# A change to a kernel

A Trainium2 kernel in raw Bass. Each change is traced through the code before it is run; then its result is given, and at the end why.

## The inputs

From the reference program:

~~~python
D_MODEL = 2048
BATCH = 1
SEQ = 256
DEPTH = 1
DEC_BATCH = 8
DEC_SEQ = 8
PAST_LEN = 2048
PAGE_SIZE = 128
A_WIDTH = D_MODEL // 4
A_GROUPS = 4
A_DIM = A_WIDTH // A_GROUPS
CHUNK = 128
B_WIDTH = D_MODEL // 2
B_HEAD_DIM = 64
B_HEADS = B_WIDTH // B_HEAD_DIM
M_WIDTH = D_MODEL // 4
M_HEADS = 4
M_HEAD_DIM = M_WIDTH // M_HEADS
N_MEM = 256
DILATIONS = ((128, 1), (512, 4), (2048, 16))
WINDOW_MAX = 2048
N_BUCKETS = 32
MAX_DISTANCE = 2048
N_GROUPS = 4
EXPERTS_PER_GROUP = 8
N_EXPERTS = N_GROUPS * EXPERTS_PER_GROUP
TOP_K = 2
EXPERT_FF = D_MODEL // 8
IN_COLS = 2 * A_WIDTH + 3 * B_WIDTH + M_WIDTH
EPS = 1e-6
kernel_name = "hybrid_gmlp_dilated_memory_hmoe_step"
_drawn_inputs = setup_inputs
def setup_inputs(seed: int = 0) -> dict:
    key = jax.random.key(seed)
    ks = jax.random.split(key, 32)
    f32 = jnp.float32
    def nrm(k, shape, scale=1.0):
        return jax.random.normal(k, shape, f32) * scale
    def gain(k, shape):
        return 1.0 + 0.01 * jax.random.normal(k, shape, f32)
    wb = min(WINDOW_MAX, PAST_LEN)
    dsc = D_MODEL ** -0.5
    return {
        "x_prompt": nrm(ks[0], (BATCH, SEQ, D_MODEL)),
        "x_sample": nrm(ks[1], (DEC_BATCH, DEC_SEQ, D_MODEL)),
        "mem_prompt": nrm(ks[2], (BATCH, N_MEM, D_MODEL)),
        "cache_win_k": nrm(ks[3], (DEPTH, DEC_BATCH, wb, B_HEADS, B_HEAD_DIM)),
        "cache_win_v": nrm(ks[4], (DEPTH, DEC_BATCH, wb, B_HEADS, B_HEAD_DIM)),
        "cache_mem_k": nrm(ks[5], (DEPTH, DEC_BATCH, N_MEM, M_HEADS, M_HEAD_DIM)),
        "cache_mem_v": nrm(ks[6], (DEPTH, DEC_BATCH, N_MEM, M_HEADS, M_HEAD_DIM)),
        "rel_bias": nrm(ks[7], (N_BUCKETS, B_HEADS), 0.2),
        "g_mix": gain(ks[8], (DEPTH, D_MODEL)),
        "w_in": nrm(ks[9], (DEPTH, D_MODEL, IN_COLS), dsc),
        "g_av": gain(ks[10], (DEPTH, A_GROUPS, A_DIM)),
        "w_s": nrm(ks[11], (DEPTH, A_GROUPS, CHUNK, CHUNK), CHUNK ** -0.5),
        "b_s": nrm(ks[12], (DEPTH, A_GROUPS, CHUNK), 0.1),
        "g_qb": gain(ks[13], (DEPTH, B_HEAD_DIM)),
        "g_kb": gain(ks[14], (DEPTH, B_HEAD_DIM)),
        "g_qm": gain(ks[15], (DEPTH, M_HEAD_DIM)),
        "g_km": gain(ks[16], (DEPTH, M_HEAD_DIM)),
        "g_mem": gain(ks[17], (DEPTH, D_MODEL)),
        "w_mem_kv": nrm(ks[18], (DEPTH, D_MODEL, 2 * M_WIDTH), dsc),
        "w_out": nrm(ks[19], (DEPTH, D_MODEL, D_MODEL), dsc),
        "g_ffn": gain(ks[20], (DEPTH, D_MODEL)),
        "w_router_group": nrm(ks[21], (DEPTH, D_MODEL, N_GROUPS), dsc),
        "w_router_expert": nrm(ks[22], (DEPTH, N_GROUPS, D_MODEL, EXPERTS_PER_GROUP), dsc),
        "w_gate": nrm(ks[23], (DEPTH, N_EXPERTS, D_MODEL, EXPERT_FF), dsc),
        "w_up": nrm(ks[24], (DEPTH, N_EXPERTS, D_MODEL, EXPERT_FF), dsc),
        "w_down": nrm(ks[25], (DEPTH, N_EXPERTS, EXPERT_FF, D_MODEL), EXPERT_FF ** -0.5),
    }
def setup_inputs(seed=0):
    import zlib
    import numpy as np
    out = dict(_drawn_inputs(seed))
    spreads = {}
    factors = {'g_mix': 3.21,
     'g_av': 4.063,
     'g_qb': 8.0,
     'g_kb': 5.852,
     'g_qm': 8.0,
     'g_km': 5.476,
     'g_mem': 5.628}
    for name, (base, spread) in spreads.items():
        noise = np.random.default_rng([zlib.crc32(name.encode()), seed]).standard_normal(out[name].shape)
        drawn = base * np.exp(spread * noise) if base else spread * noise
        out[name] = __import__('jax').numpy.asarray(drawn.astype(out[name].dtype))
    for name, factor in factors.items():
        out[name] = (out[name] * factor).astype(out[name].dtype)
    return out
~~~

## The kernel

This version passes the check below. Parts that the changes do not touch are left out, as marked.

~~~python
import math
from contextlib import ExitStack
import numpy as np
import concourse.bass as bass
from concourse import mybir
F32 = mybir.dt.float32
U32 = mybir.dt.uint32
I32 = mybir.dt.int32
ALU = mybir.AluOpType
ACT = mybir.ActivationFunctionType
X = mybir.AxisListType.X
ds = bass.ds
P = 128
D = 2048
KT = D // P
# ... lines 16 to 18 left out
ROWS = [(0, 128), (128, 128), (256, 64)]
H, DH = 16, 64
HP = H // 2
# ... lines 22 to 24 left out
EPS = 1e-6
NEG = -1e30
COLS = 512
QTR = 4
K4 = KT // QTR
SLOTS_W = 3
HALF = COLS // 2
NCHUNK = 9
X_V, X_QM, X_VA, X_U = (2, 5), 6, 7, 8
HOME = (0, 1, 2, 0, 1, 3, 0, 1, 2)
Z_QK, Z_KQ, Z_V, Z_QM, Z_VA, Z_U = 0, 1, (2, 3), 0, 1, 2
H2 = HP // 2
UNITS_M, UNITS_X = 4 * QTR, NCHUNK * QTR * 3
# ... lines 38 to 48 stand in the diff
    for n, at in enumerate(START):
        if at <= s < at + 7:
            return n, s - at
    return None, None
KEYS_A, KEYS_B = 512, 768
KEYS = KEYS_A + KEYS_B
VT = KEYS // P
NKEY = KEYS + NSAMPLE
DIST0 = PAST + NQ - 1
TABLE = 2560
# ... lines 59 to 86 left out
def hybrid_step(nc, x_rows, mem_rows, x_t, mem_t, w_proj, w_o, kc, vc, mkc, mvc, cst_d, gv_d,
                relb_d, onehot_d, w_gu, w_dn, mst_d, o_y, o_k, o_v, o_va, o_mk, o_mv,
                bias_d, bias_q_d):
    with ExitStack() as ctx:
# ... lines 91 to 96 left out
        stat = sb("stat", [P, 256])
# ... lines 98 to 100 left out
        ps = ctx.enter_context(nc.psum_tensor("ps", [P, 8, 512], F32))
# ... lines 102 to 117 left out
        A_KV = A_T + 4 * 2 * HALF
# ... lines 119 to 122 left out
        A_Y = 27648
        A_H = A_Y + KT * NT
        A_Z = A_H
        A_N2 = A_H + 3 * D
        A_SC = A_N2
# ... lines 128 to 133 left out
        A_S = A_N2 + 3 * D
# ... lines 135 to 148 left out
        xst = area(A_KV + 4096, 2, D)
        mk = area(A_SP, 2, COLS)
        table = area(A_SC, TABLE)[0:H, :]
        onehot = area(A_Y + 1280, TABLE)[0:33, :]
        relb = area(A_Y + 1280 + TABLE, H)[0:33, :]
# ... lines 154 to 177 left out
        fresh = area(A_S + D + 512, 4, HALF)
# ... lines 179 to 184 left out
        def down(u):
            return area(A_R[slot(u)], 2, D)
        hres = area(A_H, 3, D)
        yres = area(A_N2, 3, D)
# ... lines 189 to 192 left out
        squares = area(A_S + D, COLS)
        y4 = area(A_S + D, D)
        assert A_S + 2 * D == ARENA and A_N2 + 2 * PIECE == A_S + D
# ... lines 196 to 206 left out
        actT = field(stat, 184, 2, SLOTS)
# ... lines 208 to 225 left out
        R0 = A_S + D
# ... lines 227 to 254 left out
        assert NMORE * 32 <= 848 and 1452 + NMORE + 96 <= D
        s_gain, s_cst, s_gv, s_relb = sem("s_gain"), sem("s_cst"), sem("s_gv"), sem("s_relb")
        s_xst = [sem(f"s_xst{i}") for i in range(2)]
# ... lines 258 to 263 left out
        w_mixed, mix_used, first_copied, products_added = sem("w_mixed"), sem("mix_used"), sem("first_copied"), sem("products_added")
        mem_mixed, x_mixed, y_mixed = sem("mem_mixed"), sem("x_mixed"), sem("y_mixed")
        dv, po = sem("dv"), sem("po")
        dset, mem_scaled, xt_scaled, sumsq, ms_ready, rs_ready = sem("dset"), sem("mem_scaled"), sem("xt_scaled"), sem("sumsq"), sem("ms_ready"), sem("rs_ready")
        tab_mm, tab_cp, tab_out, rows_out = sem("tab_mm"), sem("tab_cp"), sem("tab_out"), sem("rows_out")
# ... lines 269 to 296 left out
        NORM_X, NORM_MEM = 0, 3
        st_rs = stat[:, 8:16]
        st_n = stat[:, 16:64]
        st_nr = stat[:, 64:112]
        st_m = stat[:, 112:124]
        st_l = stat[:, 124:136]
        st_r = stat[:, 136:148]
        st_hq = stat[:, 160:172]
        st_h = stat[:, 148:151]
        st_part, st_sums = stat[:, 176:179], stat[:, 180:183]
        PART = (slice(0, 512), slice(512, 1024), slice(1024, NKEY))
        st_hr = stat[:, 152:155]
# ... lines 309 to 322 left out
        def _(sp):
# ... lines 324 to 340 left out
            for n in range(2):
                sp.dma_start(xst[:, n], mem_rows[n * P:(n + 1) * P, :]).then_inc(s_xst[n], 16)
# ... lines 343 to 347 left out
                k = slice(q * K4, (q + 1) * K4)
                sp.dma_start(xT[:, k], x_t[:, k]).then_inc(s_xt[q], 16)
            sp.wait_ge(unit_done, 4)
            weights(4)
            x_columns(0)
            sp.wait_ge(unit_done, 6)
            weights(5)
            def x_tile(n):
                r0, m = ROWS[n]
                sp.wait_ge(sumsq, n + 1)
# ... lines 358 to 376 stand in the diff
                sp.dma_start(bias_p[p % 2], bass.AP(tensor=bias_d.tensor, offset=p * 2 * TABLE + DIST0 - 255,
                                                    ap=[[1, P], [TABLE, 2], [1, 256]])).then_inc(bp_loaded[p % 2], 16)
            def sample_bias(f):
                for j in range(2):
                    rows = bias_q_d[64 * f:64 * f + 64]
                    sp.dma_start(bias_s[64 * j:64 * j + 64, 0:PAST], rows[:, 0:PAST]).then_inc(bs_loaded[f], 16)
                    sp.dma_start(bias_s[64 * j:64 * j + 64, PAST + 56:PAST + 64], rows[:, PAST:PAST + NQ]).then_inc(bs_loaded[f], 16)
            def keys(n, j):
                if n:
                    sp.wait_ge(spv_mm, 3 * n - 2 + j)
                a = HP * sum(KEYS_P[:j])
                sp.dma_start(kp[j], kc[n, :, a:a + HP * KEYS_P[j]]).then_inc(kv_loaded[j], 16)
            def values(n, j):
                sp.wait_ge(s_mm, 3 * n + j + 1)
                a = HP * sum(KEYS_P[:j])
                sp.dma_start(vp[j], vc[n, :, a:a + HP * KEYS_P[j]]).then_inc(kv_loaded[j], 16)
            for s in range(UNITS_X):
                if s % 3 == 2:
# ... lines 395 to 409 stand in the diff
                if n is not None and i >= 4 and n + 1 < NUNIT:
                    keys(n + 1, i - 4)
                for p, at in enumerate(PAIR_AT[:-2]):
                    if s == at + 2:
                        window_bias(p + 2)
                if s == START[3] + 3:
                    sp.wait_ge(s_used, 12)
                    sample_bias(1)
                if s == START[7] + 4:
# ... lines 419 to 437 left out
            for n, (r0, m) in enumerate(ROWS):
# ... lines 439 to 482 left out
            for t, (r0, m) in enumerate(ROWS):
# ... lines 484 to 491 left out
        def _(pe):
            mm, tr = nc.tensor.matmul, nc.tensor.transpose
            def unit(i, bank, t, src, kq, first, final):
                pe.wait_ge(w_loaded[i % SLOTS_W], w_count(i))
                r0, m = ROWS[t]
                for k in range(K4):
                    kt = kq * K4 + k
                    last = mm(ps[:, bank + t, :], src[:, kt, r0:r0 + m], wring[:, i % SLOTS_W, k, :],
                              start=first and k == 0, stop=final and k == K4 - 1)
                last.then_inc(unit_done, 1)
            def small_unit(i, bank, col, src, kq, first, final):
                pe.wait_ge(w_loaded[i % SLOTS_W], w_count(i))
                for k in range(K4):
                    kt = kq * K4 + k
                    for j in range(2):
                        last = mm(ps[64 * j:64 * j + 64, bank, col:col + HALF], src[:, kt, NPROMPT:NT],
# ... lines 508 to 510 left out
            def product(v, j, left, right, first, opens, final):
                for a in range(2):
                    last = mm(psum[:, regions(v)[j - 1]], left[a], right[:, a], start=first and opens and a == 0,
# ... lines 514 to 541 left out
            for k in range(K4):
                pe.wait_ge(w_first[k], 16)
                pe.wait_ge(mem_scaled, k + 1)
                for t in range(2):
                    last = mm(ps[:, t, :], memT[:, k, t * P:(t + 1) * P], wring[:, 0, k, :], start=k == 0, stop=False)
                    if k == K4 - 1:
                        last.then_inc(unit_done, 1)
            for i in range(1, 2 * QTR):
                if i < QTR:
                    pe.wait_ge(mem_scaled, K4 + i)
                    for t in range(2):
                        unit(i, 0, t, memT, i, False, i == QTR - 1)
                else:
# ... lines 555 to 569 stand in the diff
                kind, w = n // 4, n % 4
                pe.wait_ge(normed, (1, 2, 3, 4, 5, 6)[kind])
                if n == 0:
                    pe.wait_ge(z_ready, 4)
                if n == 12:
                    pe.wait_ge(y_used, 4)
                if n == 20:
                    pe.wait_ge(y_used, 8)
                if n >= 2:
                    pe.wait_ge(tr_used, n - 1)
                for t, (r0, m) in enumerate(ROWS[:2] if kind == 0 else ROWS):
# ... lines 581 to 584 left out
                    if kind in (1, 3) and m == P:
                        last = mm(ps[:, 3 + n % 2, r0:r0 + m], src, c("flip"), start=True, stop=True)
# ... lines 587 to 589 left out
            def pair_scores(p):
# ... lines 591 to 595 left out
                mm(ps[:, 3, 0:128], qT[lo, hp, 0:128], kT[lo, hp, 0:128], start=True, stop=True)
                mm(ps[:, 4, 0:128], qT[hi, hp, 0:128], kT[hi, hp, 0:128], start=True, stop=True)
                mm(ps[:, 3, 128:384], qT[lo, hp, 128:256], kT[lo, hp, 0:256], start=True, stop=True).then_inc(sc_mm, 1)
                mm(ps[:, 4, 128:384], qT[hi, hp, 128:256], kT[hi, hp, 0:256], start=True, stop=True).then_inc(sc_mm, 1)
            def pair_turn(p):
                pe.wait_ge(sc_read, 2 * p + 2)
                for k in range(2):
                    pe.wait_ge(p_ready, 2 * p + k + 1)
                    for a in range(0, 384, 128):
                        last = mm(ps[:, 3 + k, a:a + 128], sc_p[k][:, a:a + 128], c("flip"), start=True, stop=True)
                    last.then_inc(pt_mm, 1)
            def pair_values(p):
# ... lines 608 to 614 left out
                mm(ps[lo, 3, 0:256], v(0, 0), sc_p[0][:, 0:256], start=True, stop=False, skip_group_check=True)
                mm(ps[hi, 3, 0:256], v(1, 0), sc_p[1][:, 0:256], start=True, stop=False, skip_group_check=True)
                mm(ps[lo, 3, 128:256], v(0, 1), sc_p[0][:, 256:384], start=False, stop=True, skip_group_check=True)
                mm(ps[hi, 3, 128:256], v(1, 1), sc_p[1][:, 256:384], start=False, stop=True, skip_group_check=True).then_inc(pv_mm, 1)
            def mhead_scores(g):
                if g == 0:
                    pe.wait_ge(tr_used, 24)
                else:
                    pe.wait_ge(sc_read, H + g)
                mm(ps[:, 3, 0:256], qmT[:, g, 0:128], mkT[:, g, :], start=True, stop=True)
                mm(ps[:, 3, 256:512], qmT[:, g, 128:256], mkT[:, g, :], start=True, stop=True).then_inc(sc_mm, 1)
            def mhead_turn(g):
                pe.wait_ge(p_ready, H + g + 1)
# ... lines 628 to 633 left out
            def mhead_values(g):
                pe.wait_ge(pt_ready, H + g + 1)
                pt = sc_p[g % 3]
                mm(ps[:, 4, 0:256], mv[:, 0, g * DG:(g + 1) * DG], pt[:, 0:256], start=True, stop=False)
                mm(ps[:, 4, 0:256], mv[:, 1, g * DG:(g + 1) * DG], pt[:, 256:512], start=False, stop=True).then_inc(pv_mm, 1)
            def qk(n, j):
# ... lines 640 to 649 left out
                for half in range(2):
                    for g in range(4):
                        e = 2 * g + half
                        last = mm(ps[32 * g:32 * g + 32, 6, 0:w], qpad[:, e * 128 + 32 * g:e * 128 + 32 * g + 32],
                                  kp[j][:, e, :], start=half == 0, stop=half == 1)
                if j == 2:
                    for half in range(2):
                        for g in range(4):
                            e = 2 * g + half
                            last = mm(ps[32 * g:32 * g + 32, 6, w:w + NSAMPLE], qpad[:, e * 128 + 32 * g:e * 128 + 32 * g + 32],
# ... lines 660 to 668 left out
            def pv(n, j):
# ... lines 670 to 675 left out
                for t in range(4 * j, min(4 * j + 4, 11)):
                    for g in range(4):
# ... lines 678 to 681 left out
                        last = mm(ps[32 * g:32 * g + 32, 5, 0:256], pt_s[0:w, t, 32 * g:32 * g + 32], v, start=t == 0, stop=t == VT)
                last.then_inc(spv_mm, 1)
            def fold(n):
                pe.wait_ge(s_masked, n + 1)
                for j in range(2):
                    last = mm(ps[:, 5, 256 + 32 * j:288 + 32 * j], y_s[:, j * 128:(j + 1) * 128], c("wsel"), start=True, stop=True)
                last.then_inc(fold_mm, 1)
            def memory_scores(r):
# ... lines 690 to 692 left out
                for h in range(G):
                    for b in range(4):
                        last = mm(ps[32 * b:32 * b + 32, 6, 0:256], qmpad[:, b * 160 + h * 32:b * 160 + h * 32 + 32],
# ... lines 696 to 702 left out
            def memory_values(r):
# ... lines 704 to 706 left out
                for t in range(2):
                    for b in range(4):
                        last = mm(ps[32 * b:32 * b + 32, 5, :], pt_m[:, r, t, 32 * b:32 * b + 32], mvb[:, b, t, :],
                                  start=t == 0, stop=t == 1)
                last.then_inc(mpv_mm, 1)
            def memory_fold(r):
                pe.wait_ge(m_masked, r + 1)
                for h in range(G):
                    last = mm(ps[:, 5, 32 * h:32 * h + 32], y_m[:, h * 128:(h + 1) * 128], c("msel"), start=True, stop=True)
                last.then_inc(mfold_mm, 1)
            def gate_products(g):
                if g == 0:
                    pe.wait_ge(normed, 7)
                    pe.wait_ge(sc_read, H + G)
                    pe.wait_ge(pt_ready, H + G)
# ... lines 722 to 726 left out
                for t in range(2):
                    mm(ps[:, 3 + g, t * 128:(t + 1) * 128], wst[:, g, :], z[:, Z_VA, t, cols], start=True, stop=True)
                mm(ps[0:64, 3 + g, 256:384], wsbd[0:64, g, :], z[0:64, Z_VA, 2, cols], start=True, stop=True).then_inc(gate_mm, 1)
            def gate_turn(g):
                pe.wait_ge(gated, g + 1)
                for t, (r0, m) in enumerate(ROWS):
                    last = tr(ps[:, 3 + g, r0:r0 + m], z[0:m, Z_U, t, g * DG:(g + 1) * DG], ident[0:m, 0:m])
                last.then_inc(gate_tr, 1)
            for s in range(UNITS_X):
# ... lines 736 to 747 left out
                for p, at in enumerate(PAIR_AT):
                    if s == at + 3:
                        pair_values(p)
                for p, at in enumerate(PAIR_AT):
                    if s == at:
                        pair_scores(p)
                for g, at in enumerate(MHEAD_AT):
# ... lines 755 to 780 left out
                if GATE_AT <= s < GATE_AT + G:
                    gate_products(s - GATE_AT)
                for g, at in enumerate(MHEAD_AT):
                    if s == at + 2:
                        mhead_values(g)
                for g, at in enumerate(MHEAD_AT):
                    if s == at + 1:
                        mhead_turn(g)
                for p, at in enumerate(PAIR_AT):
                    if s == at + 2:
                        pair_turn(p)
                for k, at in enumerate(TURN_AT):
                    if s == at:
                        turn(k)
            def turn_n2(ch, t):
                r0, m = ROWS[t]
# ... lines 797 to 801 left out
            def route_sums(ch, a, b):
                pe.wait_ge(wr_ready, 1)
                pe.wait_ge(n2T_ready, 3 * ch + (3 if b == NT else 2))
                for k in range(4):
                    kt = 4 * ch + k
                    last = mm(ps[0:36, 6, a:b], wr[:, kt, :], n2T[:, ch % 2, k, a:b], start=kt == 0, stop=kt == KT - 1 and b == NT)
# ... lines 808 to 846 left out
            def keep_busy(n):
                for _ in range(n):
                    mm(ps[:, 5, :], ident, hres[:, 0, 0:512], start=True, stop=True)
            keep_busy(3)
            pe.wait_ge(onehots, 1)
            mm(ps[:, 3, 0:96], c("ltri"), asum.rearrange("p t e -> p (t e)"), start=True, stop=False, skip_group_check=True)
            pe.wait_ge(onehots, 2)
            mm(ps[:, 3, 32:96], c("ones"), acc[:, 0:2].rearrange("p t e -> p (t e)"), start=False, stop=True, skip_group_check=True)
            mm(ps[:, 4, 0:32], c("ones"), acc[:, 2], start=True, stop=True).then_inc(ranks, 1)
            keep_busy(2)
            def gather(s, made):
                pe.wait_ge(p_made, made)
                for t, (_, m) in enumerate(ROWS):
                    for j in range(4):
                        last = mm(ps[32 * j:32 * j + 32, 1, :], pm[0:m, t, 32 * s:32 * s + 32],
# ... lines 862 to 870 left out
            def experts(i, first, final):
                for s in range(BODY):
                    b = s % BATCH
                    pe.wait_ge(xgT_ready, i * BODY + (s + 1))
                    for h in range(2):
                        loaded(i, first, 3 * s + h)
                        w = gate_up(3 * s + h if first else 3 * s + h + 3 * BODY)
                        for k in range(KT // 2):
                            kt = KT // 2 * h + k
                            g = 32 * (kt % 4)
                            last = mm(ps[g:g + 32, 0, :], xgT[:, s % 2, kt, :], w[:, k, :],
# ... lines 882 to 886 left out
                    for f in range(4):
                        last = mm(ps[:, 2, 32 * f:32 * f + 32], part[:, 128 * f:128 * f + 128], sel, start=True, stop=True)
# ... lines 889 to 893 left out
                    for j in range(2):
                        for g in range(4):
                            last = mm(ps[32 * g:32 * g + 32, 3, :], actT[:, j, :], w[:, j, 512 * g:512 * g + 512],
# ... lines 897 to 902 left out
                    for t, (r0, m) in enumerate(ROWS):
# ... lines 904 to 907 left out
                    for t in range(2):
                        for n in range(4):
                            if t:
                                pe.wait_ge(added[0], i * 8 + (4 * half + n + 1))
                            mm(ps[:, 4 + n, :], pwT[:, t * P:(t + 1) * P], y4[:, 512 * n:512 * n + 512],
                               start=True, stop=True).then_inc(comb_mm, 1)
                    for n in range(2):
                        pe.wait_ge(added[1], i * 8 + (4 * half + n + 1))
                        for j in range(2):
                            last = mm(ps[64 * j:64 * j + 64, 4 + n, :], pwT[:, 2 * P:NT], y4[:, 1024 * n + 512 * j:1024 * n + 512 * j + 512],
# ... lines 918 to 927 left out
        def _(act):
            copy = nc.scalar.copy
            def memory_quarter(q):
                k = slice(q * K4, (q + 1) * K4)
                act.dma_start(memT[:, k], mem_t[:, k]).then_inc(s_memt[q], 16)
            for k in range(K4):
                act.dma_start(memT[:, k], mem_t[:, k]).then_inc(m_first[k], 16)
            act.wait_ge(m_first[1], 16)
            memory_quarter(1)
            act.wait_ge(m_first[3], 16)
# ... lines 938 to 948 stand in the diff
                nc.scalar.activation(mk[:, t], ps[:, t, :], ACT.Copy, scale=st_rs[:, NORM_MEM + t:NORM_MEM + t + 1]).then_inc(z_ready, 1)
            def first_product(v, last_unit, out):
                act.wait_ge(unit_done, last_unit)
                r = regions(v)[0]
                copy(out[:, 0:4:3], psum[:, r:r + 1].to_broadcast([P, 2, HALF])).then_inc(first_copied, 1)
            first_product(0, UNITS_M - 1, quarters(mv))
# ... lines 955 to 960 stand in the diff
                    act.wait_ge(products_added, 4 * (1 + ch) + 3 + t)
                    nc.scalar.activation(z[:, HOME[ch], t], z[:, HOME[ch], t], f,
                                         scale=st_rs[:, NORM_X + t:NORM_X + t + 1]).then_inc(z_ready, 1)
                act.wait_ge(products_added, 4 * (1 + ch) + 4)
                for j in range(2):
                    last = nc.scalar.activation(z[0:64, HOME[ch], 2, HALF * j:HALF * j + HALF], ps[64 * j:64 * j + 64, 7, HALF:COLS], f,
                                                scale=st_rs[64 * j:64 * j + 64, NORM_X + 2:NORM_X + 3])
                last.then_inc(z_ready, 1)
            def evict_first(ch):
# ... lines 970 to 978 left out
            def turned(n):
                kind, w = n // 4, n % 4
                act.wait_ge(tr_done, n + 1)
                if n == 0:
                    act.wait_ge(tab_cp, TABLE // 512)
# ... lines 984 to 989 left out
            def head_exp(h):
# ... lines 991 to 994 left out
                nc.scalar.activation(sc_p[b][:, 0:w0], sc_p[b][:, 0:w0], ACT.Exp, bias=m[:, 0:1], accum_out=l[:, 0:1])
                nc.scalar.activation(sc_p[b][:, w0:w], sc_p[b][:, w0:w], ACT.Exp, bias=m[:, 1:2],
                                     accum_out=l[:, 1:2]).then_inc(exp_done, 1)
            def head_turned(h):
                w = 384 if h < H else 512
                act.wait_ge(pt_mm, h + 1)
                copy(sc_p[place(h)[0]][:, 0:w], ps[:, 3 + h % 2 if h < H else 4, 0:w]).then_inc(pt_ready, 1)
            def sample_exp(n):
                act.wait_ge(smx, n + 1)
                for j in range(3):
                    nc.scalar.activation(sc_s[:, PART[j]], sc_s[:, PART[j]], ACT.Exp, bias=st_m[:, 10:11],
                                         accum_out=st_sums[:, j:j + 1]).then_inc(sexp, 1)
# ... lines 1007 to 1013 left out
                    copy(pt_s[:, 8:10], ps[:, 6, 0:256].rearrange("p (t n) -> p t n", t=2))
                    copy(pt_s[0:64, 10], ps[0:64, 6, 256:384]).then_inc(spt_ready, 1)
            def memory_exp(r):
                act.wait_ge(mmx, r + 1)
                nc.scalar.activation(p_m[:, r], ps[:, 6, 0:256], ACT.Exp, bias=st_m[:, 6 + r:7 + r], scale=S_MEM,
                                     accum_out=st_l[:, 6 + r:7 + r]).then_inc(mexp, 1)
            def memory_copy(r):
                act.wait_ge(mpt_mm, r + 1)
                copy(pt_m[:, r], ps[:, 6, 0:256].rearrange("p (t n) -> p t n", t=2)).then_inc(mpt_ready, 1)
# ... lines 1023 to 1028 stand in the diff
                if n is not None and 3 <= i <= 5:
                    sample_turned(n, i - 3)
                for p, at in enumerate(PAIR_AT):
                    if s == at:
                        head_exp(2 * p)
                        head_exp(2 * p + 1)
                for g, at in enumerate(MHEAD_AT):
                    if s == at:
                        head_exp(H + g)
                if n is not None and i == 2:
# ... lines 1039 to 1043 left out
                for p, at in enumerate(PAIR_AT):
# ... lines 1045 to 1047 left out
                for g, at in enumerate(MHEAD_AT):
                    if s == at + 1:
                        head_turned(H + g)
                for k, at in enumerate(TURN_AT):
# ... lines 1052 to 1056 left out
            def square(ch, t):
                m = ROWS[t][1]
                act.wait_ge(h_ready, 3 * ch + t + 1)
                act.wait_ge(sumsq, 5 + 3 * ch + t)
                nc.scalar.activation(squares[0:m, :], hres[0:m, t, ch * COLS:(ch + 1) * COLS], ACT.Square,
                                     accum_out=st_hq[0:m, 3 * ch + t:3 * ch + t + 1]).then_inc(sumsq, 1)
            def turned_n2(ch, t):
                r0, m = ROWS[t]
# ... lines 1065 to 1106 left out
        def _(dve):
            link = Steps(dve, dv)
            V = nc.vector
            V.memset(stat[:, :], 1.0).then_inc(dset, 1)
# ... lines 1111 to 1113 left out
            for k in range(K4):
                dve.wait_ge(m_first[k], 16)
                V.tensor_tensor(memT[:, k], memT[:, k], c("gmem")[:, k:k + 1].to_broadcast([P, NMEM]), ALU.mult).then_inc(mem_scaled, 1)
            for q in range(1, QTR):
                dve.wait_ge(s_memt[q], 16)
                part = memT[:, q * K4:(q + 1) * K4]
                V.tensor_tensor(part, part, c("gmem")[:, q * K4:(q + 1) * K4].unsqueeze(2).to_broadcast([P, K4, NMEM]),
                                ALU.mult).then_inc(mem_scaled, 1)
# ... lines 1122 to 1159 left out
                V.tensor_tensor(out[:, 1:3], out[:, 3:4].to_broadcast([P, 2, HALF]), psum[:, r[4]:r[6] + 1:r[6] - r[4]], ALU.add).then_inc(products_added, 1)
                dve.wait_ge(products_added, 4 * v + 2)
                V.tensor_tensor(out[:, 1:4:2], out[:, 1:3], psum[:, r[2]:r[4] + 1:r[4] - r[2]], ALU.add).then_inc(products_added, 1)
            def add_fourth(v, out):
                dve.wait_ge(products_added, 4 * v + 3)
                dve.wait_ge(unit_done, mixed_unit(4 * v + 7) + (v > 0))
                r = regions(v)
                V.tensor_tensor(out[:, 2], out[:, 2], psum[:, r[3]], ALU.add).then_inc(products_added, 1)
            for q in range(QTR):
                dve.wait_ge(mem_scaled, K4 + q if q else K4)
# ... lines 1170 to 1177 stand in the diff
                V.tensor_tensor(part, part, c("gmix")[:, q * K4:(q + 1) * K4].unsqueeze(2).to_broadcast([P, K4, NT]),
                                ALU.mult).then_inc(xt_scaled, 1)
                dve.wait_ge(xt_scaled, q + 1)
                mix_tokens(xT, x_mix, q, x_mixed)
            mix_weights(5)
            x_quarter(0)
# ... lines 1184 to 1191 stand in the diff
            mix_weights(8)
            x_quarter(3)
            state = {"n": 1}
            norms = [(mk, 8, DG, "km", z[:, 3, 0:2], 4),
                     (z[:, Z_QK], 24, DH, "qb", z[:, 3], 4 + 3),
                     (z[:, Z_KQ], 24, DH, "kb", z[:, 3], 4 + 6),
                     (z[:, Z_QK], 24, DH, "qb", z[:, 3], 4 + 12),
                     (z[:, Z_KQ], 24, DH, "kb", z[:, 3], 4 + 15),
                     (z[:, Z_QM], 12, DG, "qm", z[:, 2], 4 + 21),
                     (z[:, Z_VA], 12, DG, "av", z[:, 2], 4 + 24)]
            def squares_of(k):
# ... lines 1203 to 1210 left out
                V.tensor_tensor(scratch, src, src, ALU.mult).then_inc(squared, 1)
            def sums_of(k):
                _, groups, e, _, scratch, _ = norms[k]
                dve.wait_ge(squared, k + 1)
                link(V.tensor_reduce(st_n[:, 0:groups], scratch.rearrange("p n (h e) -> p (n h) e", e=e), X, ALU.add))
                V.tensor_scalar(st_n[:, 0:groups], st_n[:, 0:groups], 1.0 / e, EPS, ALU.mult, ALU.add).then_inc(ms_ready, 1)
                state["n"] += 1
            def scale_by_root(k):
                src, groups, e, _, _, _ = norms[k]
                dve.wait_ge(rs_ready, state["n"])
                hh = COLS // e
                for t in range(src.shape[1]):
                    v = src[:, t].rearrange("p (h e) -> p h e", e=e)
                    last = V.tensor_tensor(v, v, st_nr[:, t * hh:(t + 1) * hh].unsqueeze(2).to_broadcast([P, hh, e]), ALU.mult)
                last.then_inc(rooted, 1)
            def scale_by_gain(k):
# ... lines 1227 to 1232 left out
                for t in range(src.shape[1]):
# ... lines 1234 to 1238 left out
                    last = V.tensor_tensor(v, v, gb, ALU.mult)
                last.then_inc(normed, 1)
            def head_max(h):
# ... lines 1242 to 1245 left out
                if h < H:
# ... lines 1247 to 1249 left out
                    V.scalar_tensor_tensor(sc_p[b][:, 0:128], ps[:, 3 + b, 0:128], S_WIN, bias[:, 128:256], ALU.mult, ALU.add)
                    last = V.scalar_tensor_tensor(sc_p[b][:, 128:384], ps[:, 3 + b, 128:384], S_WIN, bias, ALU.mult, ALU.add)
                else:
                    last = V.tensor_scalar(sc_p[b][:, :], ps[:, 3, :], S_MEM, None, ALU.mult)
# ... lines 1254 to 1257 left out
            def head_share(h):
# ... lines 1259 to 1261 left out
                V.tensor_scalar(sc_p[b][:, 0:w0], sc_p[b][:, 0:w0], st_r[:, 2 * b:2 * b + 1], None, ALU.mult)
                V.tensor_scalar(sc_p[b][:, w0:w], sc_p[b][:, w0:w], st_r[:, 2 * b + 1:2 * b + 2], None, ALU.mult).then_inc(p_ready, 1)
# ... lines 1264 to 1278 left out
            def soften(n, j):
# ... lines 1280 to 1287 left out
                if j == 0:
                    last = V.scalar_tensor_tensor(sc_s[:, 0:512], ps[:, 6, :], S_WIN, bias_s[:, 1536:2048], ALU.mult, ALU.add)
                if j == 1:
                    last = V.scalar_tensor_tensor(sc_s[:, 512:1024].rearrange("p (m s) -> p m s", s=8), ps[:, 6, :].rearrange("p (m s) -> p m s", s=8),
                                                  S_WIN, bB[:, 0:64], ALU.mult, ALU.add)
                if j == 2:
                    V.scalar_tensor_tensor(sc_s[:, 1024:1280].rearrange("p (m s) -> p m s", s=8), ps[:, 6, 0:256].rearrange("p (m s) -> p m s", s=8),
                                           S_WIN, bB[:, 64:96], ALU.mult, ALU.add)
                    for k in range(2):
                        rows, at = slice(64 * k, 64 * k + 64), PAST + 56 - 8 * (2 * (n % 4) + k)
                        last = V.scalar_tensor_tensor(sc_s[rows, 1280:1344], ps[rows, 6, 256:320], S_WIN, bias_s[rows, at:at + NSAMPLE],
                                                      ALU.mult, ALU.add)
# ... lines 1300 to 1310 left out
            def sample_mask(n):
                dve.wait_ge(srec, n + 1)
                dve.wait_ge(spv_mm, 3 * n + 3)
                V.scalar_tensor_tensor(y_s, ps[:, 5, 0:256], st_r[:, 10:11], c("wmask"), ALU.mult, ALU.mult).then_inc(s_masked, 1)
# ... lines 1315 to 1332 left out
            def memory_max(r):
                dve.wait_ge(msc_mm, r + 1)
                link(V.tensor_reduce(st_m[:, 8 + r:9 + r], ps[:, 6, 0:256], X, ALU.max))
                V.tensor_scalar(st_m[:, 6 + r:7 + r], st_m[:, 8 + r:9 + r], -S_MEM, None, ALU.mult).then_inc(mmx, 1)
            def memory_mask(r):
# ... lines 1338 to 1340 left out
                V.scalar_tensor_tensor(y_m, ps[:, 5, :], st_r[:, 6 + r:7 + r], c("mmask"), ALU.mult, ALU.mult).then_inc(m_masked, 1)
# ... lines 1342 to 1345 left out
            def gate(g):
                cols = slice(g * DG, (g + 1) * DG)
                dve.wait_ge(gate_mm, g + 1)
                V.scalar_tensor_tensor(z[:, Z_U, 0:2, cols], ps[:, 3 + g, 0:256].rearrange("p (t n) -> p t n", t=2),
                                       c("bs")[:, g:g + 1], z[:, Z_U, 0:2, cols], ALU.add, ALU.mult)
                V.scalar_tensor_tensor(z[0:64, Z_U, 2, cols], ps[0:64, 3 + g, 256:384],
                                       c("bss", 64)[:, g:g + 1], z[0:64, Z_U, 2, cols], ALU.add, ALU.mult).then_inc(gated, 1)
            dve.wait_ge(s_cst, 32)
            for s in range(UNITS_X):
# ... lines 1355 to 1359 left out
                for p, at in enumerate(PAIR_AT):
# ... lines 1361 to 1363 left out
                for g, at in enumerate(MHEAD_AT):
                    if s == at + 1:
                        head_share(H + g)
                if n is not None and i == 3:
                    sample_rec(n)
                for p, at in enumerate(PAIR_AT):
# ... lines 1370 to 1372 left out
                for g, at in enumerate(MHEAD_AT):
                    if s == at:
                        head_max(H + g)
# ... lines 1376 to 1394 left out
                for p, at in enumerate(PAIR_AT):
                    if s == at + 3:
                        head_out(p)
                for g, at in enumerate(MHEAD_AT):
                    if s == at + 2:
                        head_out(HP + g)
                for u in range(NUNIT):
                    if s == START[u] - 1:
                        pad_q(u)
                if s == MEM_AT - 1:
                    memory_pad(0)
                if s in (99, 101, 103):
                    dve.wait_ge(y_used, HP + G if s == 103 else HP)
                    if s == 99:
# ... lines 1409 to 1414 stand in the diff
                    mix_second(9 + s // 3)
                for k, at in enumerate(NORM_AT):
                    if s == at:
                        squares_of(k)
                    if s == at + 1:
                        sums_of(k)
                    if s == at + 3:
                        scale_by_root(k)
                    if s == at + 4:
# ... lines 1424 to 1427 left out
            for ch in range(3):
                for q in range(QTR):
# ... lines 1430 to 1437 left out
                    if ch == 0 and q == 2:
                        dve.wait_ge(gate_tr, G)
                        V.memset(lgT[:, NT:3 * P], 0.0).then_inc(dset, 1)
                        V.tensor_tensor(wr, wr, c("gff").unsqueeze(2).to_broadcast([P, KT, 36]), ALU.mult).then_inc(wr_ready, 1)
# ... lines 1442 to 1452 left out
            for t, (_, m) in enumerate(ROWS):
# ... lines 1454 to 1459 left out
            dve.wait_ge(sumsq, 5 + 12)
            link(V.tensor_reduce(st_h, st_hq.rearrange("p (c t) -> p t c", t=3), X, ALU.add))
            V.tensor_scalar(st_h, st_h, 1.0 / D, EPS, ALU.mult, ALU.add).then_inc(ms_ready, 1)
            state["n"] += 1
# ... lines 1464 to 1480 left out
            link(V.scalar_tensor_tensor(prod, goh.unsqueeze(3).to_broadcast([P, 3, 4, 8]), -3e38,
                                        lg[:, :, 4:36].rearrange("p t (g e) -> p t g e", g=4), ALU.mult, ALU.add))
# ... lines 1483 to 1498 left out
            V.tensor_scalar(eid32, eid, float(SLOTS), 1.0, ALU.mult, ALU.add)
# ... lines 1500 to 1505 left out
            def scale_rows(a, b):
                return V.tensor_tensor(pm[:, :, a:b], pm[:, :, a:b], st_hr[:, 0:3].unsqueeze(2).to_broadcast([P, 3, b - a]), ALU.mult)
            def scale_columns(k):
                return V.tensor_tensor(xgT[:, k], xgT[:, k], c("gx").unsqueeze(2).to_broadcast([P, KT, SLOTS]), ALU.mult)
            dve.wait_ge(ranks, 1)
            link(V.tensor_tensor(pick, moh, ps[:, 3, 0:96].rearrange("p (t e) -> p t e", t=3).unsqueeze(1).to_broadcast([P, 2, 3, 32]), ALU.mult))
            link(V.tensor_reduce(rankf, pick, X, ALU.add))
            V.tensor_scalar(late, rankf, float(SLOTS), 4096.0, ALU.is_ge, ALU.mult)
# ... lines 1514 to 1516 left out
            dve.wait_ge(rs_ready, state["n"])
# ... lines 1518 to 1526 left out
            V.tensor_scalar(cntf[:, 0:1], incl[:, 31:32], 1.0 / BODY, NEXP // BODY - 1 + 0.5 - 0.5 / BODY, ALU.mult, ALU.add)
            link(V.tensor_tensor(base, incl, more, ALU.subtract))
            V.tensor_copy(cnt_i[:, 0:1], cntf[:, 0:1]).then_inc(routed, 1)
            link(V.tensor_tensor(pickb, moh, base.unsqueeze(1).unsqueeze(1).to_broadcast([P, 2, 3, 32]), ALU.mult))
# ... lines 1531 to 1539 left out
            link(V.tensor_tensor(blkf, blkf, geq[:, :, :, 0:1], ALU.mult))
            link(V.tensor_tensor(blkf, blkf, eid, ALU.add))
            link(V.tensor_tensor(blkf, blkf, fullf, ALU.subtract))
            link(V.scalar_tensor_tensor(posf, blkf, float(SLOTS), rankf, ALU.mult, ALU.add))
            link(V.tensor_scalar(sid, posf, 1.0, None, ALU.add))
            link(V.tensor_tensor(w1p, top[:, :, 1:2], top[:, :, 0:1], ALU.subtract))
            V.tensor_tensor(dd, w1p, st_hr[:, 0:3].unsqueeze(2), ALU.mult).then_inc(route_d, 1)
# ... lines 1547 to 1554 left out
            link(V.tensor_tensor(wk[:, 1], dd, wk[:, 0], ALU.mult))
            def experts(i, first, final):
                for s in range(BODY):
# ... lines 1558 to 1565 left out
                    V.tensor_tensor(actT, sg.rearrange("p (j n) -> p j n", j=2), ps[:, 2, 64:128].rearrange("p (j n) -> p j n", j=2),
                                    ALU.mult).then_inc(act_ready, 1)
                    if b == 1:
                        V.tensor_tensor(own, own, wk.to_broadcast([P, 2, 3, P]), ALU.mult).then_inc(scaled, 1)
# ... lines 1570 to 1604 left out
        def _(pool):
# ... lines 1606 to 1608 left out
            pool.dma_start(relb[:, :], relb_d).then_inc(s_relb, 16)
            pool.dma_start(onehot[:, :], onehot_d).then_inc(s_relb, 16)
            pool.wait_ge(po, 1)
            pool.wait_ge(tab_cp, TABLE // 512)
            pool.dma_start(bias_d, table[:, :]).then_inc(tab_out, 16)
            def rsqrt(n, out, in_):
                pool.wait_ge(ms_ready, n)
                g.tensor_tensor(out, in_, nhalf[:, 0:in_.shape[1]], ALU.pow).then_inc(rs_ready, 1)
                pool.wait_ge(rs_ready, n)
            def store_k(f):
                cols = slice(f * 512, (f + 1) * 512)
                pool.dma_start(o_k[0:256, cols].rearrange("(t p) n -> p t n", p=P), z[:, Z_KQ, 0:2, :]).then_inc(st_k[f], 16)
                pool.dma_start(o_k[256:320, cols], z[0:64, Z_KQ, 2, :]).then_inc(st_k[f], 16)
            def store_v(f):
# ... lines 1623 to 1629 stand in the diff
            pool.wait_ge(unit_done, UNITS_M)
            g.memset(z[64:128, 0:2, 2, :], 0.0).then_inc(po, 1)
            pool.wait_ge(po, 2)
            pool.wait_ge(z_ready, 4)
            pool.dma_start(o_mv.rearrange("(t p) n -> p t n", p=P), mv).then_inc(st_mem, 16)
# ... lines 1635 to 1658 stand in the diff
    df = np.maximum(d, 1).astype(np.float32)
    large = exact + (np.log(df / np.float32(exact)) / np.float32(math.log(2048 / exact)) * np.float32(16)).astype(np.int32)
    return np.where(d < exact, d, np.minimum(large, 31))
def constants():
    dist = DIST0 - np.arange(TABLE)
    count = sum(((dist >= 0) & (dist <= w) & (dist % dl == 0)).astype(int) for w, dl in ((128, 1), (512, 4), (2048, 16)))
    onehot = np.zeros((33, TABLE), np.float32)
    onehot[distance_bucket(dist), np.arange(TABLE)] = 1
    onehot[32] = np.where(count > 0, np.log(np.maximum(count, 1)), NEG)
    c = {n: np.zeros((P, w), np.float32) for n, (_, w) in CST.items()}
# ... lines 1669 to 1683 left out
    return onehot, c, m
def kernel(**inputs):
# ... lines 1686 to 1688 left out
    onehot, c, mst = constants()
    x = np.concatenate([a["x_prompt"].reshape(NPROMPT, D), a["x_sample"].reshape(NSAMPLE, D)])
    mem = a["mem_prompt"].reshape(NMEM, D)
# ... lines 1692 to 1699 left out
    def reached(cache):
        late = cache[:, PAST - KEYS_A:]
        early = cache[:, 0:PAST - KEYS_A].reshape(NBATCH, 96, 16, H, DH)[:, :, 0:8].reshape(NBATCH, KEYS_B, H, DH)
# ... lines 1703 to 1726 left out
    relb = np.concatenate([a["rel_bias"], np.ones((1, H), np.float32)])
    w_gu = np.concatenate([a["w_gate"][0], a["w_up"][0]], axis=2).reshape(NEXP, 4, KT, 32, 2 * FF).transpose(0, 1, 3, 2, 4)
    w_gu = w_gu.reshape(NEXP, P, KT, 2 * FF)
    w_dn = a["w_down"][0].reshape(NEXP, 2, P, D).transpose(0, 2, 1, 3)
    ins = {
        "x_rows": x, "mem_rows": mem, "x_t": columns(x), "mem_t": columns(mem), "w_proj": w_proj, "w_o": w_o,
        "kc": kc, "vc": vc, "mkc": mkc, "mvc": mvc, "cst_d": np.concatenate([c[n] for n in CST], axis=1),
        "gv_d": gv, "relb_d": relb, "onehot_d": onehot, "w_gu": w_gu, "w_dn": w_dn,
        "mst_d": mst,
    }
    outs = {"o_y": (NT, D), "o_k": (NT, 1024), "o_v": (NT, 1024), "o_va": (192, 512), "o_mk": (NMEM, 512), "o_mv": (NMEM, 512)}
    scratch = {"bias_d": ((H, TABLE), F32), "bias_q_d": ((P, PAST + NQ), F32)}
# ... lines 1739 to 1750 left out
    return (y[0:256].reshape(1, 256, D), y[256:].reshape(NBATCH, NQ, D),
            k[0:256].reshape(1, 1, 256, H, DH), v[0:256].reshape(1, 1, 256, H, DH),
            va[0:128].reshape(1, 1, 128, G, DG), r["o_mk"].reshape(1, 1, NMEM, G, DG), r["o_mv"].reshape(1, 1, NMEM, G, DG),
            k[256:].reshape(1, NBATCH, NQ, H, DH), v[256:].reshape(1, NBATCH, NQ, H, DH),
            va[128:].reshape(1, NBATCH, NQ, G, DG))
~~~

## The check

Each version is built for the chip and then run in the instruction-level simulator with its race detector on. The run must end, and the outputs must be finite and agree with the reference within bounds. A version can fail by a data race, a semaphore race, a deadlock, NaN or inf, wrong values, a read of memory that it has not written, or a refusal by the build. The simulator fills memory that was never written with NaN and refuses most reads of bytes that still belong to an earlier tile.

## Change 1, to the kernel above

~~~diff
--- before.py
+++ after.py
@@ -38,11 +38,11 @@
 NUNIT = NBATCH
 START = (34, 42, 50, 58, 66, 73, 80, 87)
 MEM_AT = 94
-GATE_AT = 102
+GATE_AT = 104
 PAIR_AT = (37, 41, 45, 49, 71, 75, 79, 83)
-MHEAD_AT = (92, 94, 96, 98)
+MHEAD_AT = (93, 95, 97, 99)
 NORM_AT = (4, 13, 25, 49, 61, 85, 97)
-TURN_AT = [10, 11, 12, 13, 19, 20, 21, 22, 30, 31, 32, 33, 61, 61, 62, 62, 66, 66, 67, 67, 90, 90, 91, 91]
+TURN_AT = [10, 11, 12, 13, 19, 20, 21, 22, 30, 31, 32, 33, 61, 61, 62, 62, 66, 66, 67, 67, 91, 91, 92, 92]
 def place(h):
     return (h % 2, 128, 384) if h < H else ((h - H) % 3, 256, 512)
 def sample_step(s):
@@ -358,19 +358,18 @@
                 sp.dma_start(xst[0:m, n % 2], x_rows[r0:r0 + m, :]).then_inc(s_xst[n % 2], 16)
                 if m < P:
                     sp.dma_start(xst[m:2 * m, n % 2], x_rows[r0:r0 + m, :]).then_inc(s_xst[n % 2], 16)
-            x_tile(0)
-            x_tile(1)
             x_columns(1)
             sp.wait_ge(unit_done, 8)
             weights(6)
             x_columns(2)
             x_columns(3)
-            x_tile(2)
             for i in (7, 8, 9, 10):
                 sp.wait_ge(unit_done, 2 * (i - 2))
                 weights(i)
                 if i == 7:
                     sp.dma_start(gv[:, :], gv_d.partition_broadcast(P)).then_inc(s_gv, 16)
+            x_tile(0)
+            x_tile(1)
             def window_bias(p):
                 if p >= 2:
                     sp.wait_ge(sc_read, 2 * (p - 1))
@@ -395,15 +394,16 @@
                     sp.wait_ge(unit_done, UNITS_M + s + 1)
                     weights(11 + s // 3)
                 if s == 5:
+                    x_tile(2)
                     sp.wait_ge(tab_out, 16)
                     window_bias(0)
                     window_bias(1)
                     sp.wait_ge(rows_out, 16 * NQ)
                     sp.wait_ge(dset, 2)
                     sample_bias(0)
-                if s in (8, 11, 14):
+                if s in (11, 14, 17):
                     sp.wait_ge(sumsq, 5)
-                    keys(0, s // 3 - 2)
+                    keys(0, s // 3 - 3)
                 n, i = sample_step(s)
                 if n is not None and i <= 2:
                     values(n, i)
@@ -555,15 +555,13 @@
                     q = i % QTR
                     pe.wait_ge(mem_mixed, q + 1)
                     plain_products(i, 0, memT, q, mem_mix, q == 0, q == QTR - 1)
-                    if q == 0:
-                        pe.wait_ge(tab_cp, 4)
                     mixed_products(i, 0, memT, q, mem_mix, q == 0, q == QTR - 1)
                 if i == QTR - 1:
                     pe.wait_ge(s_relb, 32)
-                    for n in range(TABLE // 512):
-                        if n >= 2:
-                            pe.wait_ge(tab_cp, n - 1)
-                        mm(ps[0:H, 6 + n % 2, :], relb[:, :], onehot[:, n * 512:(n + 1) * 512], start=True, stop=True).then_inc(tab_mm, 1)
+                    for n in range(4):
+                        last = mm(ps[32 * n:32 * n + H, 6, :], relb[:, :], onehot[:, n * 512:(n + 1) * 512], start=True, stop=True)
+                    last.then_inc(tab_mm, 1)
+                    mm(ps[0:H, 2, :], relb[:, :], onehot[:, 4 * 512:TABLE], start=True, stop=True).then_inc(tab_mm, 1)
             pe.wait_ge(s_cst, 32)
             pe.wait_ge(tab_cp, TABLE // 512)
             def turn(n):
@@ -938,11 +936,12 @@
             memory_quarter(2)
             act.wait_ge(s_memt[1], 16)
             memory_quarter(3)
-            tiles = [(P, NORM_MEM), (P, NORM_MEM + 1)] + [(P, NORM_X + t) for t in range(len(ROWS))]
+            def tile_sums(n, col):
+                act.wait_ge(s_xst[n % 2], 16 * (n // 2 + 1 + (n == 4)))
+                nc.scalar.activation(xst[:, n % 2], xst[:, n % 2], ACT.Square, accum_out=stat[:, col:col + 1]).then_inc(sumsq, 1)
             act.wait_ge(dset, 1)
-            for n, (m, col) in enumerate(tiles):
-                act.wait_ge(s_xst[n % 2], 16 * (n // 2 + 1 + (n == 4)))
-                nc.scalar.activation(xst[0:m, n % 2], xst[0:m, n % 2], ACT.Square, accum_out=stat[0:m, col:col + 1]).then_inc(sumsq, 1)
+            for n in range(2):
+                tile_sums(n, NORM_MEM + n)
             act.wait_ge(rs_ready, 1)
             for t in range(2):
                 act.wait_ge(unit_done, 6 + t + 1)
@@ -955,6 +954,8 @@
             for t in range(2):
                 act.wait_ge(products_added, 3 + t)
                 nc.scalar.activation(mv[:, t], mv[:, t], ACT.Copy, scale=st_rs[:, NORM_MEM + t:NORM_MEM + t + 1]).then_inc(z_ready, 1)
+            for t in range(3):
+                tile_sums(2 + t, NORM_X + t)
             def evict(ch):
                 f = ACT.Gelu if ch in (X_VA, X_U) else ACT.Copy
                 for t in range(2):
@@ -1023,6 +1024,8 @@
             for s in range(UNITS_X):
                 if s % 12 == 10:
                     evict_first(s // 12)
+                if s == 11:
+                    act.wait_ge(rs_ready, 3)
                 if s % 12 == 11:
                     evict(s // 12)
                 n, i = sample_step(s)
@@ -1170,8 +1173,9 @@
                 mix_tokens(memT, mem_mix, q, mem_mixed)
             mix_weights(4)
             for n in range(TABLE // 512):
-                dve.wait_ge(tab_mm, n + 1)
-                V.tensor_copy(table[:, n * 512:(n + 1) * 512], ps[0:H, 6 + n % 2, :]).then_inc(tab_cp, 1)
+                dve.wait_ge(tab_mm, 1 + n // 4)
+                g = 32 * (n % 4)
+                V.tensor_copy(table[:, n * 512:(n + 1) * 512], ps[g:g + H, 6 if n < 4 else 2, :]).then_inc(tab_cp, 1)
             def x_quarter(q):
                 dve.wait_ge(s_xt[q], 16)
                 part = xT[:, q * K4:(q + 1) * K4]
@@ -1184,8 +1188,9 @@
             mix_weights(6)
             x_quarter(1)
             mix_weights(7)
-            dve.wait_ge(sumsq, 5)
-            V.tensor_scalar(stat[:, 0:5], stat[:, 0:5], 1.0 / D, EPS, ALU.mult, ALU.add).then_inc(ms_ready, 1)
+            mem_sums = stat[:, NORM_MEM:NORM_MEM + 2]
+            dve.wait_ge(sumsq, 2)
+            V.tensor_scalar(mem_sums, mem_sums, 1.0 / D, EPS, ALU.mult, ALU.add).then_inc(ms_ready, 1)
             x_quarter(2)
             add_products(0, quarters(mv))
             add_fourth(0, quarters(mv))
@@ -1409,6 +1414,11 @@
                         dve.wait_ge(msc_mm, 2)
                         dve.wait_ge(spv_mm, 24)
                     mix_tokens(yT, y_mix, (s - 97) // 2, y_mixed)
+                if s == 9:
+                    x_sums = stat[:, NORM_X:NORM_X + 3]
+                    dve.wait_ge(sumsq, 5)
+                    V.tensor_scalar(x_sums, x_sums, 1.0 / D, EPS, ALU.mult, ALU.add).then_inc(ms_ready, 1)
+                    state["n"] += 1
                 if s % 3 == 1:
                     mix_first(9 + s // 3)
                 if s % 3 == 2:
@@ -1623,7 +1633,7 @@
                 cols = slice(f * 512, (f + 1) * 512)
                 pool.dma_start(o_v[0:256, cols].rearrange("(t p) n -> p t n", p=P), z[:, Z_V[f], 0:2, :]).then_inc(st_v[f], 16)
                 pool.dma_start(o_v[256:320, cols], z[0:64, Z_V[f], 2, :]).then_inc(st_v[f], 16)
-            rsqrt(1, st_rs[:, 0:5], stat[:, 0:5])
+            rsqrt(1, st_rs[:, NORM_MEM:NORM_MEM + 2], stat[:, NORM_MEM:NORM_MEM + 2])
             for q in range(NQ):
                 pool.dma_start(bias_q_d.rearrange("(h q) n -> h q n", q=NQ)[:, q, :],
                                table[:, DIST0 - PAST - q:DIST0 - q + NQ]).then_inc(rows_out, 16)
@@ -1635,24 +1645,25 @@
             rsqrt(2, st_nr[:, 0:8], st_n[:, 0:8])
             pool.wait_ge(normed, 1)
             pool.dma_start(o_mk.rearrange("(t p) n -> p t n", p=P), mk).then_inc(st_mem, 16)
-            rsqrt(3, st_nr[:, 0:24], st_n[:, 0:24])
+            rsqrt(3, st_rs[:, NORM_X:NORM_X + 3], stat[:, NORM_X:NORM_X + 3])
             rsqrt(4, st_nr[:, 0:24], st_n[:, 0:24])
+            rsqrt(5, st_nr[:, 0:24], st_n[:, 0:24])
             pool.wait_ge(normed, 3)
             store_k(0)
             pool.wait_ge(z_ready, 4 + 9)
             store_v(0)
-            rsqrt(5, st_nr[:, 0:24], st_n[:, 0:24])
             rsqrt(6, st_nr[:, 0:24], st_n[:, 0:24])
+            rsqrt(7, st_nr[:, 0:24], st_n[:, 0:24])
             pool.wait_ge(normed, 5)
             store_k(1)
             pool.wait_ge(z_ready, 4 + 18)
             store_v(1)
-            rsqrt(7, st_nr[:, 0:12], st_n[:, 0:12])
             rsqrt(8, st_nr[:, 0:12], st_n[:, 0:12])
+            rsqrt(9, st_nr[:, 0:12], st_n[:, 0:12])
             pool.wait_ge(normed, 7)
             pool.dma_start(o_va[0:128, :], z[:, Z_VA, 1, :]).then_inc(st_va, 16)
             pool.dma_start(o_va[128:192, :], z[0:64, Z_VA, 2, :]).then_inc(st_va, 16)
-            rsqrt(9, st_hr[:, 0:3], st_h[:, 0:3])
+            rsqrt(10, st_hr[:, 0:3], st_h[:, 0:3])
 def distance_bucket(dist):
     d = np.maximum(dist, 0)
     exact = 16
~~~

### Trace

1. Hunks in diff order.
 - Constants: `GATE_AT` 102→104, `MHEAD_AT` one later, and the last four `TURN_AT` entries one later (banks 3 to 6; `sc_p`, `qmT`).
 - SP: `x_tile(0)` and `x_tile(1)` move behind `weights(10)`, and `x_tile(2)` moves to s=5 (`xst`, `s_xst`, `sumsq`).
 - SP: `keys(0, j)` moves to s=11, 14, 17.
 - PE: table products go to four quadrants of bank 6 plus bank 2. `tab_mm` now gets 2 increments, and two kinds of `tab_cp` wait go.
 - Act: x sums move behind the `mv` scaling, and `rs_ready` 3 is awaited at s=11.
 - DVE: table copies read the new places. Memory sums finish after `sumsq` 2 and x sums at s=9.
 - Pool: `rsqrt` is renumbered, with a new number 3.

2. Table products. Operands are `relb` [33,16] and 512 columns of `onehot`; outputs are `ps[32n:32n+16, 6]` for n=0..3. Each starts on a quadrant and fills one 2 KiB bank. Does a later `start=True` harm an earlier result? The Trainium skill's PSUM page states that the clear covers bank × written quadrants and leaves data alone, and each product is single. All four use the same rows and differ in column tile, so one bank may be shared. The fifth takes columns 2048 to 2559 into `ps[0:16, 2]`.

3. Counts. The last of four products gives `tab_mm` 1 and bank 2 gives 2. DVE waits `1 + n // 4`: 1,1,1,1,2. The TensorE page says matmuls complete in program order, so the single increment covers all four. The copies give `tab_cp` 5 as before, which PE, Pool and `turned(0)` await as `TABLE // 512`.

4. Copy legality. Input starts at partitions 0, 32, 64, 96 and output at 0. It is one PSUM input of 16 partitions within a quadrant, fp32. A shifted start is nothing new: Act reads `ps[64 * j:64 * j + 64, 7, ...]` into `z[0:64, ...]`. The source and `table` never overlap.

5. Removed waits. The waits `tab_cp, n - 1` protected reuse of banks 6 and 7, and no table region is now reused. The wait `tab_cp, 4` before `mixed_products` protected bank 7, since after four copies only bank 6 (n=4) was outstanding. Does product set v=0 touch 6 or 2? Touching 6 was already unguarded. Set v=0 avoids 0 and 1, where `mk` waits for Act. `regions` is left out; the first turn, in bank 3, waits `z_ready, 4`, which includes `mv`. That suits v=0 living in 3, 4, 5 and 7, leaving 2 to the x chunks. The x chunks start after `pe.wait_ge(tab_cp, TABLE // 512)`, so the bank-2 read closes there. Bank 2 under v=0 stays unproved from print.

6. Staging buffer. Slots for sums 0..4 are 0,1,0,1,0. `s_xst[0]` reaches 16 (memory), 32 (x 0), 64 (two DMAs of x 2), and Act awaits 16, 32, 16*(2+1+1)=64. `s_xst[1]` reaches 16, 32 and Act awaits the same. Refills wait `sumsq` 1, 2, 3, each after the square of the previous tenant. All 128 rows of tile 2 are written by its two loads, so the full `xst[:, n % 2]` reads nothing unwritten.

7. Does anything now overwrite `xst` while it lives longer? Its range is A_KV+4096 to +8192. `keys` still waits `sumsq, 5`. `sample_bias(0)` waits `rows_out`, formerly behind all five sums through `rsqrt(1)`, now behind two. `bias_s` is used together with the key buffers; the latter's offsets are left out, but keys waiting on `sumsq` 5 marks them as the aliases. Buffers live alongside the keys, such as `x_mix` and `bias_s`, cannot share those bytes.

8. Stall of Act. It sits in the third x sum until SP at s=5. SP first needs `unit_done` 22, then `sumsq` 3. PE units s=0..5 use weights 8 and 9; DVE mixes 8 before the loop and 9 at s=1,2. Act's `mv` scaling precedes the sums and needs only `add_products(0)` and `add_fourth(0)`, before the DVE loop. `squares_of(0)` at s=4 needs `z_ready` 4, already given. No cycle shows.

9. Middle of that chain. `weights(10)` needs `unit_done` 16, all memory units, and these need `mem_mixed` and weights through 7, issued earlier in SP. The memory `rs_ready` 1 needs `sumsq` 2 only; Pool reaches `rsqrt(1)` after `tab_cp` 5. All are reached without any x sum.

10. Root numbering. Start n=1: the `mk` sums at s=5 wait for and give `ms_ready` 2 (n=2), and the root is taken at s=7. At s=9, `ms_ready` 3 and n=3. The norm at 13 gives sums at 14 and n=4, matching `rsqrt(4, ... 0:24)`. Then 5 (24), 6 (24), 7 (24), 8 (12), 9 (12), then 10 for `st_h`. DVE n ends at 1+7+1+1=10. Pool's order 2, `normed` 1 (s=8), 3, 4, 5 agrees with DVE order.

11. Who writes x roots before Act reads them? `rsqrt(3)` writes `st_rs[:, 0:3]`; Act waits `rs_ready, 3` at s=11 before `evict(0)`. `evict_first(0)` at s=10 has its body left out, but `evict` scales z in place afterwards, so the first copy is unscaled. Columns 3 and 4 finished by DVE are disjoint from columns 0 to 2 that Act writes later.

12. Keys index: s=11,14,17 gives s//3-3 = 0,1,2. First use is near START[0]=34, so all three are issued in time and wait `sumsq` 5.

13. Later turns. Turns 20,21 at s=91 and 22,23 at s=92; `normed` 6 comes at 85+4=89. `mhead_scores(0)` at 93 waits `tr_used` 24, given by Act at 92. Turn 22 waits `tr_used` 21, turn 23 waits 22, both given at 91. `memory_pad(0)` at 93 follows too.

14. Memory heads. The last scores are at 99, share and turn at 100, values and `head_out` at 101. DVE's `y_used, HP + G` wait is at 103, later in its queue. Gate products run s=104..107, inside 108 units; the first waits `normed` 7 (97+4=101), `sc_read` and `pt_ready`. Would `gate` or `gate_turn` fall off the loop? They need chunk 8 of z, scaled by Act only at s=107, so they belong after the loop. The parity against memory steps at 94 on changes. DVE shares precede PE turns and Act copies follow; the memory steps' in-step order is left out, and no printed line makes PE await a later Act copy.

15. Weighing. Counts, slots and root numbers agree everywhere visible. The riskiest new access is the table product in bank 2; its read is closed against x chunks by the `tab_cp` 5 wait, with v=0 placement inferred. Next is the longer life of `xst`, closed by `keys` waiting `sumsq, 5`. The forecast is a pass.

Verdict before the run: it passes the check (chance of passing: 82 in 100).

### Result

The version passed the check. It also gave the right result on a Trainium2 chip.

## Why change 1 passed

A near version failed with a data race:

~~~text
PsumBankConflict: PSUM bank conflict (core 0): PE WRITE(ps) and the earlier DVE READ(ps) both use PSUM bank 7, partitions 0-31, and nothing orders them: the earlier instruction is DVE instruction #35 and engine PE is only synchronized with DVE instructions through #34.
Prior Instruction I-6233 : DVE TensorCopy wait:S[tab_mm]>=2 out=[dt.float32@arena_set+40960:[[49152, 16], [1, 512]]] in=[dt.float32@ps_set+3584:[[4096, 16], [1, 512]]]  update:S[tab_cp]++1
[cut]
~~~

From that version to this one:

~~~diff
--- before.py
+++ after.py
@@ -556,6 +556,4 @@
                     pe.wait_ge(mem_mixed, q + 1)
                     plain_products(i, 0, memT, q, mem_mix, q == 0, q == QTR - 1)
-                    if q == 0:
-                        pe.wait_ge(tab_cp, 4)
                     mixed_products(i, 0, memT, q, mem_mix, q == 0, q == QTR - 1)
                 if i == QTR - 1:
@@ -564,5 +562,5 @@
                         last = mm(ps[32 * n:32 * n + H, 6, :], relb[:, :], onehot[:, n * 512:(n + 1) * 512], start=True, stop=True)
                     last.then_inc(tab_mm, 1)
-                    mm(ps[0:H, 7, :], relb[:, :], onehot[:, 4 * 512:TABLE], start=True, stop=True).then_inc(tab_mm, 1)
+                    mm(ps[0:H, 2, :], relb[:, :], onehot[:, 4 * 512:TABLE], start=True, stop=True).then_inc(tab_mm, 1)
             pe.wait_ge(s_cst, 32)
             pe.wait_ge(tab_cp, TABLE // 512)
@@ -1178,5 +1176,5 @@
                 dve.wait_ge(tab_mm, 1 + n // 4)
                 g = 32 * (n % 4)
-                V.tensor_copy(table[:, n * 512:(n + 1) * 512], ps[g:g + H, 6 + n // 4, :]).then_inc(tab_cp, 1)
+                V.tensor_copy(table[:, n * 512:(n + 1) * 512], ps[g:g + H, 6 if n < 4 else 2, :]).then_inc(tab_cp, 1)
             def x_quarter(q):
                 dve.wait_ge(s_xt[q], 16)
~~~

The easiest place to break is the reuse of a PSUM bank after a table copy. In the near version PE writes bank 7, likely in `mixed_products` for memory, with no order against the last copy.

The near version put the fifth table product in bank 7 and kept `pe.wait_ge(tab_cp, 4)`. That wait covers copies n=0 to 3, the four reads of bank 6. The fifth copy, DVE instruction #35, reads bank 7, and nothing orders the PE write after it. The message says just that: PE is synchronized "only" through #34, the wait is `S[tab_mm]>=2`, and the input offset 3584 is bank 7. The PE instruction is not named; it is likely one of `mixed_products` at q == 0.

In the kernel before the change, copies n=1 and n=3 read bank 7, so count 4 covered it; the fifth read bank 6.

This version puts the fifth product in bank 2. Its copy gives `tab_cp` 5, and `pe.wait_ge(tab_cp, TABLE // 512)` holds PE before the x units. With bank 7 free of table data, the count-4 wait has nothing left to guard. The bodies that place v=0 are left out; the pass shows no unordered write to banks 6 or 2.

The deciding rule, two engines on one bank × quadrant must be ordered, is in the message and in the Trainium skill's PSUM page.

The trace in hindsight. Step 5 decided it: it tied `tab_cp, 4` to bank 7, found n=4 on bank 6, and closed bank 2 against the x chunks with the count-5 wait. One clause of step 10 is false: the `mk` sums at s=5 give `ms_ready` 2 but do not wait for it; `sums_of` waits for `squared`, and the root waits for `rs_ready` 2. The numbering is right. Steps 5, 7, 11 and 14 rested partly on left-out lines: `regions`, the arena offsets, `evict_first` and the order of the memory steps. The near message confirms that PE writes bank 7 after the four-copy wait, which agrees with the inferred "3, 4, 5 and 7" on bank 7 only. The pass settles, for the simulator, the doubts on bank 2 under v=0, on the longer life of `xst` and on the later heads and gates. The separate chip run gave the right result.

To carry over. When table results move to other PSUM banks, recount for each bank which copy reads it last, and check that the wait before the next PE write to that bank reaches that copy's increment.
